# A change to a kernel

A Trainium2 kernel in raw Bass. Each change is traced through the code before it is run; then its result is given, and at the end why.

## The inputs

From the reference program:

~~~python
D_MODEL = 1024
BATCH = 1
SEQ = 512
DEPTH = 1
GRID_W = 64
CTX_LEN = 256
N_DA_HEADS = 4
DA_HEAD_DIM = 64
DA_V_DIM = 2 * DA_HEAD_DIM
QK_WIDTH = N_DA_HEADS * 2 * DA_HEAD_DIM
ATTN_WIDTH = N_DA_HEADS * DA_V_DIM
N_FOURIER_GROUPS = 4
FOURIER_GROUP_DIM = 128
FOURIER_WIDTH = N_FOURIER_GROUPS * FOURIER_GROUP_DIM
MIX_WIDTH = ATTN_WIDTH + FOURIER_WIDTH
IN_PROJ_WIDTH = 2 * QK_WIDTH + ATTN_WIDTH + FOURIER_WIDTH
ROPE_THETA = 10000.0
ROPE_AXIS_DIM = DA_HEAD_DIM // 2
Q_BLOCK = 128
N_GROUPS = 4
EXPERTS_PER_GROUP = 8
N_EXPERTS = N_GROUPS * EXPERTS_PER_GROUP
TOP_K = 2
D_EXPERT = 512
MOE_BLOCK = 128
N_MOD = 6
EPS = 1e-6
SB_HEADS = 8
SB_HEAD_DIM = 64
SB_WIDTH = SB_HEADS * SB_HEAD_DIM
SB_BLOCK = 128
GDN_HEADS = 4
GDN_HEAD_DIM = 128
GDN_WIDTH = GDN_HEADS * GDN_HEAD_DIM
GDN_CHUNK = 64
CONV_K = 4
SPLIT_SIZES = (3 * SB_WIDTH, SB_WIDTH, 3 * GDN_WIDTH, GDN_WIDTH, GDN_HEADS, GDN_HEADS, D_MODEL, D_MODEL)
_drawn_inputs = setup_inputs
def setup_inputs(seed=0):
    out = dict(first_inputs(seed))
    for name, value in second_inputs(seed + 1).items():
        if name != "x":
            out[name + "_2"] = value
    return out
def setup_inputs(seed=0):
    import zlib
    import numpy as np
    out = dict(_drawn_inputs(seed))
    spreads = {}
    factors = {'g_mix_norm': 7.408,
     'g_ffn_norm': 3.528,
     'lambda_q1': 8.0,
     'lambda_k1': 8.0,
     'lambda_k2': 36.392,
     'g_subln': 8.0,
     'b_router_group': 8.0,
     'b_router_expert': 6.302}
    for name, (base, spread) in spreads.items():
        noise = np.random.default_rng([zlib.crc32(name.encode()), seed]).standard_normal(out[name].shape)
        drawn = base * np.exp(spread * noise) if base else spread * noise
        out[name] = __import__('jax').numpy.asarray(drawn.astype(out[name].dtype))
    for name, factor in factors.items():
        out[name] = (out[name] * factor).astype(out[name].dtype)
    return out
~~~

## The kernel

This version passes the check below. Parts that the changes do not touch are left out, as marked.

~~~python
import math
from contextlib import ExitStack
import concourse.bass as bass
from concourse import mybir
import numpy as np
F32 = mybir.dt.float32
I32 = mybir.dt.int32
U32 = mybir.dt.uint32
ALU = mybir.AluOpType
ACT = mybir.ActivationFunctionType
AX = mybir.AxisListType
P = 128
D = 1024
KD = D // P
S = 512
NT = S // P
# ... lines 17 to 35 left out
B_MOE = 18
B_SECOND = B_MOE + 3 * NEXP
SECOND = ["q", "k", "v", "gate_s", "gk", "gv", "gq", "gate_g", "ms0", "w_branch_sb_2", "ms1", "mg0", "w_branch_gdn_2", "mg1"]
RING2 = 4
CLEARED = {"cs": 1, "qscale": 3, "qz": 5, "fill": 6, "xg": 9, "stage": 10, "wab": 11, "qs": 13, "state": 16}
BROADCAST = {"lambda": 1, "gt1": 3, "ffn": 11, "rbias": 12, "postb": 13}
def from_where(**counts):
    out, n = {}, 0
    for name, steps in counts.items():
        out[name] = n
        n += steps
    return out
RMS = from_where(rstd=1, orstd=H, rstd1=NT, rstd2=2 * NT, ors2=1, frs=NT)
SMALL_EXP = from_where(c_exp=1, lambda_exp=1, router_exp=2, alog_exp=1, dt_ln=1, beta_exp=1, egc=1)
TENSOR_STEP = from_where(mod_turned=1, wcs_mm=1, logits=1, ranks_mm=1, stage_turned=1, ab_mm=1, rows_turned=1)
VECTOR_STEP = from_where(modr_zero=1, silu_c=1, gains=2, wcs=2, normed=NT + NC, lambda_sums=2, chosen=1, slots=1, flag=1, row_numbers=1, prew=1, rows_zero=1, dt_abs=1, to_last=1)
NORMS = [("final", 0), ("final", 1), ("second", 0), ("final", 2), ("second", 1), ("final", 3), ("second", 2), ("second", 3)]
def at_norm(kind, q):
    return NORMS.index((kind, q)) + 1
def count_steps(kinds):
    out = {}
    for pair in range(2):
        for lv, group in kinds:
            for p in range(2):
                for kind in group:
                    key = (kind, 2 * pair + p) + ((lv,) if lv else ())
                    out[key] = len(out) + 1
    return out
SOLVE_MM = count_steps([(0, ["grow", "kk"]), (0, ["brow", "qk"]), (0, ["k", "v"]), (0, ["u0"])]
                       + [(lv, g) for lv in range(1, 6) for g in (["y"], ["t", "u"] if lv < 5 else ["u"])]
                       + [(0, ["u", "w"])])
SOLVE_DVE = count_steps([(0, ["dec", "egl", "half"]), (0, ["mt", "intra", "qe", "u0"]), (0, ["krhs", "kdec", "vrhs"]), (0, ["t0"])]
                        + [(lv, ["t", "u"] if lv < 5 else ["u"]) for lv in range(1, 6)] + [(0, ["w"])])
STICK_PLAN = []
for _h in range(8):
    for _what in ("z", "suffix", "attend"):
        STICK_PLAN.append((_what, _h))
# ... lines 73 to 79 stand in the diff
    f = np.float32
    out = {}
    row, col = np.meshgrid(np.arange(S // 64), np.arange(64), indexing="ij")
    pos = np.stack([row.reshape(-1), col.reshape(-1)], -1).astype(f)
    inv = (f(10000.0) ** (-np.arange(0, 32, 2, dtype=f) / f(32))).astype(f)
    ang = (pos[:, :, None] * inv).astype(f)
    ang = np.concatenate([ang, ang], -1).reshape(S, HD)
    two = np.concatenate([ang, ang], -1).T
    out["rope"] = np.ascontiguousarray(np.stack([np.cos(two), np.sin(two)], 1)).astype(f)
    rot = np.zeros((P, P), f)
    for m in range(P):
        b, r = m // 32 * 32, m % 32
        rot[b + (r + 16) % 32, m] = -1.0 if r < 16 else 1.0
    n = np.arange(S)
    w = 2 * np.pi * (np.outer(n, n) % S) / S
    norm = 1.0 / math.sqrt(S * P)
    seq = np.stack([np.cos(w) * norm, -np.sin(w) * norm], 0).astype(f)
    out["dft_seq"] = np.ascontiguousarray(seq.reshape(2, NT, P, S).transpose(2, 0, 1, 3))
    c = np.arange(P)
    w = 2 * np.pi * (np.outer(c, c) % P) / P
    i, j = np.meshgrid(np.arange(P), np.arange(P), indexing="ij")
    sq = {
        "ident": np.eye(P), "ones": np.ones((P, P)), "rot": rot, "cos": np.cos(w), "sin": np.sin(w),
        "before": (i < j), "neg_from": -1.0 * (i >= j), "neg_ones": -np.ones((P, P)),
        "causal": (i <= j) & (i // CHUNK == j // CHUNK),
    }
    for lv in range(6):
        b = 1 << lv
        sq[f"join{lv}"] = (j // (2 * b) == i // (2 * b)) & (j // b % 2 == 1) & (i // b % 2 == 0)
    out["squares"] = np.ascontiguousarray(np.stack([v.astype(f) for v in sq.values()], 1))
    r = np.zeros((P, 8, NEXP), f)
    r[:, 0, :] = np.arange(NEXP)
    r[:, 1, :NGRP] = np.arange(NGRP)
    for k in range(2):
        for q in range(NT):
            r[:, 2, k * NT + q] = 2 * (q * P + np.arange(P)) + k
    r[:, 3, 0] = (np.arange(P) // CAP).astype(np.int32).view(f)
# ... lines 117 to 120 left out
def program(nc, a, t, out, scratch):
    ctx = ExitStack()
    made = {}
    def sem(name):
        if name not in made:
            made[name] = ctx.enter_context(nc.semaphore(name))
        return made[name]
    with ctx:
        ring = ctx.enter_context(nc.sbuf_tensor("ring", [P, RING, BLK], F32))
# ... lines 130 to 252 left out
        ygo = at(9472, NT, 2, D)
# ... lines 254 to 287 left out
        state = at(20480, 2, H, P)
# ... lines 289 to 349 left out
            ins.then_inc(sem("act_chain"), 1)
            act.wait_ge(sem("act_chain"), act_count[0])
# ... lines 352 to 365 left out
                act.wait_ge(sem("o_mm"), i)
            nc.scalar.copy(prT.rearrange("p a b -> p (a b)"), banks(4, NKEY)).then_inc(sem("prT"), 1)
        def act_subln(act, h):
            act.wait_ge(sem("o_mm"), NT * (h + 1))
            for q in range(NT):
                act_link(act, nc.scalar.activation(oh[:, 0:P], ps[:, 6, q * P:(q + 1) * P], ACT.Square,
                                     accum_out=oss[:, q:q + 1]))
            act_link(act, nc.scalar.activation(oln, oss, ACT.Ln, scale=1.0 / P, bias=eps))
            nc.scalar.activation(orstd, oln, ACT.Exp, scale=-0.5).then_inc(sem("rms"), 1)
        @block_.sync
        def _(sp):
            def load(n, src):
                if n >= RING:
                    sp.wait_ge(sem("blocks_used"), n - RING + 1)
                dst = block(n) if src.shape[1] == KD else block4(n)
                sp.dma_start(dst, src).then_inc(sem(f"block_in_{n % RING}"), 16)
            for n, src in enumerate(before_moe()):
                if n == B_F:
                    sp.wait_ge(sem("ctx_in"), 16)
                load(n, src)
            with sp.Fori(0, NEXP // 2) as i:
                for u in range(2):
                    for w, src in enumerate(expert_weights(2 * i + u)):
                        s_ = 3 * u + w
                        sp.wait_ge(sem("blocks_used"), 6 * i + (B_MOE - RING + 1 + s_))
                        dst = ring[:, s_, :].rearrange("p (k n) -> p k n", k=src.shape[1])
                        sp.dma_start(dst, src).then_inc(sem(f"block_in_{s_}"), 16)
            sp.wait_ge(sem("vector_step"), VECTOR_STEP["flag"] + 1)
            more = sp.value_load(flag[0:1, 0:1], min_val=0, max_val=1)
            with sp.If(more > 0):
                with sp.Fori(1, ROUNDS) as r:
                    with sp.Fori(0, NEXP) as e:
                        n = NEXP * r + e - NEXP
                        sp.wait_ge(sem("blocks_used"), B_SECOND)
                        sp.wait_ge(sem("more_done"), n + 1)
                        for w, src in enumerate(expert_weights(e)):
                            sp.dma_start(ring[:, w, :].rearrange("p (k n) -> p k n", k=src.shape[1]), src).then_inc(sem("more_in"), 16)
# ... lines 403 to 410 stand in the diff
            for q in range(NT):
                sp.wait_ge(sem("out_ready"), q + 1)
                sp.dma_start(out[0, q * P:(q + 1) * P, :], yb[:, q, :]).then_inc(sem("out_sent"), 16)
            sp.wait_ge(sem("out_sent"), 16 * NT)
        @block_.gpsimd
        def _(pool):
            nc.gpsimd.memset(cs, 0.0).then_inc(sem("cleared"), 1)
            nc.gpsimd.memset(eps, EPS).then_inc(sem("cleared"), 1)
            nc.gpsimd.memset(qscale, -0.5 * math.log(P)).then_inc(sem("cleared"), 1)
            pool.wait_ge(sem("tables_in"), 144)
            nc.gpsimd.partition_broadcast(lamb.rearrange("p a b -> p (a b)"), lamv[0:1].rearrange("p a b -> p (a b)"), P).then_inc(sem("broadcast"), 1)
            pool.wait_ge(sem("mixf_mm"), H)
            for m in range(2):
                o = HD * (1 - m)
                nc.gpsimd.memset(qz[o:o + HD, :, m, :], 0.0).then_inc(sem("cleared"), 1)
            for i in range(H * NT):
                pool.wait_ge(sem("pr_scales"), i + 1)
                e1 = ex[:, i % 2, 1, :]
                nc.gpsimd.tensor_scalar(e1, e1, rz[:, 1:2], None, ALU.mult).then_inc(sem("map1_scaled"), 1)
            pool.wait_ge(sem("mod_rows"), 2)
            pool.wait_ge(sem("rotary_q"), 2 * H + H)
            for n in range(2):
                nc.gpsimd.partition_broadcast(gt1b[:, n * 512:n * 512 + 512], modr[32 * n:32 * n + 1, 1, :], P).then_inc(sem("broadcast"), 1)
                pool.wait_ge(sem("broadcast"), n + 2)
            pool.wait_ge(sem("mod_rows"), 3)
            pool.wait_ge(sem("mixa"), H)
            pool.wait_ge(sem("rows_in"), 96)
            flat = rowt.rearrange("p a b -> p (a b)")
            for dst, src in ((gffb, flat[0:1, 0:D]), (gfb, flat[0:1, D:2 * D])):
                nc.gpsimd.partition_broadcast(dst, src, P).then_inc(sem("broadcast"), 1)
            pool.wait_ge(sem("broadcast"), 5)
            for i, (dst, r, j) in enumerate(((gsb, 2, 0), (sh2b, 1, 2), (gt2b, 2, 2))):
                for n in range(2):
                    p0 = 32 * (j + n)
                    nc.gpsimd.partition_broadcast(dst[:, n * 512:n * 512 + 512], modr[p0:p0 + 1, r, :], P).then_inc(sem("broadcast"), 1)
                    pool.wait_ge(sem("broadcast"), 2 * i + n + 6)
            nc.gpsimd.memset(fill, NO_TOKEN).then_inc(sem("cleared"), 1)
# ... lines 448 to 483 left out
                pool.wait_ge(sem("rows_picked"), u + 1)
                gather(u)
            for u in range(2):
                scatter(u)
            with pool.Fori(0, NEXP // 2) as i:
                for u in range(2):
                    pool.wait_ge(sem("xg_turned"), 2 * i + (u + 1))
                    pool.wait_ge(sem(f"xg_in_{u}"), 16 * i + 16)
                    pool.wait_ge(sem("vector_step"), VECTOR_STEP["row_numbers"] + 1)
                    pick(ixr, 1, 2 * i + (u + 2), u)
                    pool.wait_ge(sem("rows_picked"), 4 * i + (2 * u + 3))
                    pool.sem_inc(sem("seen"), 1)
                    gather(u)
                    pool.wait_ge(sem(f"ye_out_{u}"), 16 * i + 16)
                    pool.wait_ge(sem("vector_step"), VECTOR_STEP["row_numbers"] + 1)
                    pick(ixw, 2, 2 * i + u, u)
                    pool.wait_ge(sem("rows_picked"), 4 * i + (2 * u + 4))
                    pool.wait_ge(sem("ye"), 2 * i + (u + 2))
                    pool.sem_inc(sem("seen"), 1)
                    scatter(u)
            for u in range(2):
                pool.wait_ge(sem(f"xg_in_{u}"), 16 * (NEXP // 2 + 1))
                pool.wait_ge(sem(f"ye_out_{u}"), 16 * (NEXP // 2 + 1))
            more = pool.value_load(flag[0:1, 0:1], min_val=0, max_val=1)
            with pool.If(more > 0):
                with pool.Fori(1, ROUNDS) as r:
                    with pool.Fori(0, NEXP) as e:
                        n = NEXP * r + e - NEXP
                        pick(ixr, 1, r * NEXP + e, 0)
                        pick(ixw, 2, r * NEXP + e, 0)
                        pool.wait_ge(sem("rows_picked"), 2 * n + (2 * NEXP + 4))
                        pool.sem_inc(sem("seen"), 1)
                        gather(0)
                        pool.wait_ge(sem("more_ye"), n + 2)
                        pool.sem_inc(sem("seen"), 1)
                        scatter(0)
                        pool.wait_ge(sem("ye_out_0"), 16 * n + 16 * (NEXP // 2 + 2))
# ... lines 521 to 527 stand in the diff
            for m in range(2):
                o = HD * (1 - m)
                pool.wait_ge(sem("cleared"), CLEARED["qs"] - 2 + m)
                nc.gpsimd.memset(qs.rearrange("p (c m) n -> p c m n", m=2)[o:o + HD, :, m, :], 0.0).then_inc(sem("cleared"), 1)
            def later_queries(x, signal):
                nc.gpsimd.affine_select(out=x[:, 0:P], in_=x[:, 0:P], compare_op=ALU.is_gt, fill=0.0, base=0,
                                        pattern=[[1, P]], channel_multiplier=-1).then_inc(sem(signal), 1)
            pool.wait_ge(sem("cleared"), CLEARED["qs"])
            for what, h in STICK_PLAN:
                for n, kb in enumerate(reversed(range(NT))):
                    if what == "z":
                        pool.wait_ge(sem("stick_sp"), 4 * h + n + 1)
                        later_queries(spz[kb], "sp_masked")
                    elif what == "suffix":
                        pool.wait_ge(sem("stick_probs"), 4 * h + n + 1)
                        later_queries(azz[kb], "probs_masked")
            causal = CAUSAL.unsqueeze(1).to_broadcast([P, NT, P])
            for pair in range(H // 2):
                for p in range(2):
                    h = 2 * pair + p
                    pool.wait_ge(sem("dec_exp"), h + 1)
                    nc.gpsimd.tensor_tensor(dec[:, p, :, :], dec[:, p, :, :], causal, ALU.mult).then_inc(sem("dec"), 1)
                for lv in range(1, 6):
                    for p in range(2):
                        n = (5 * pair + lv - 1) * 2 + p
                        pool.wait_ge(sem("solve_dve"), SOLVE_DVE["mt", 2 * pair + p])
                        if lv > 1:
                            pool.wait_ge(sem("solve_mm"), SOLVE_MM["y", 2 * pair + p, lv - 1])
                        nc.gpsimd.tensor_tensor(Mo[:, p, :, :], MT[:, p, :, :], JOIN[lv].unsqueeze(1).to_broadcast([P, NT, P]), ALU.mult)\
                            .then_inc(sem("mo"), 1)
            pool.wait_ge(sem("solve_mm"), SOLVE_MM["w", H - 1])
            nc.gpsimd.memset(state, 0.0).then_inc(sem("cleared"), 1)
            nc.gpsimd.memset(vE, 0.0).then_inc(sem("cleared"), 1)
            nc.gpsimd.memset(vO, 0.0).then_inc(sem("cleared"), 1)
            pool.wait_ge(sem("prow_in"), 16)
            nc.gpsimd.partition_broadcast(postb, prow[0:1, :], P).then_inc(sem("broadcast"), 1)
        @block_.scalar
        def _(act):
# ... lines 566 to 686 left out
            for kind, q in NORMS:
                ready, sums, logs, out_ = ("x2", ss, lnss, rstd) if kind == "final" else ("x3", ss3, ln3, rs3)
                act.wait_ge(sem(ready), q + 1)
                act_link(act, nc.scalar.activation(ygo[:, 0, 0, :], x1[:, q, :], ACT.Square, accum_out=sums[:, q:q + 1]))
# ... lines 691 to 756 left out
            def act_merge(f):
                if f % 4 < 3:
                    act.wait_ge(sem("merge_mm"), f + 1 - (f + 1) // 4)
                else:
                    act.wait_ge(sem("blocks_used"), B_SECOND + (9, 11)[f // 4])
                act_link(act, nc.scalar.activation(merged[:, f, :], bank(4 + 2 * (f % 2)), ACT.Exp, scale=-1.0))
                act_link(act, nc.scalar.activation(merged[:, f, :], merged[:, f, :], ACT.Ln, bias=ONES[:, 0:1]))
                nc.scalar.activation(merged[:, f, :], merged[:, f, :], ACT.Exp, scale=-1.0).then_inc(sem("merge_exp"), 1)
            def merge_at(*point):
                if point in MERGE_AT and MERGE_AT[point] % 3 == 2:
                    act_merge(MERGE_AT[point] // 3)
            for n in range(2 * H):
                src = (gk, gq)[n // H][:, n % H, :]
                act.wait_ge(sem("silu_done"), 16)
                if n >= 2:
                    act.wait_ge(sem("gss_mm"), n - 1)
                nc.scalar.activation(cu[:, n % 2, :], src, ACT.Square).then_inc(sem("gsq"), 1)
                if n >= 1:
                    act_norm(act, n - 1)
                merge_at("norm", n)
            act_norm(act, 2 * H - 1)
            act.wait_ge(sem("colsab"), 1)
            nc.scalar.activation(egc, colsab[:, :, 0, :], ACT.Exp).then_inc(sem("small_exp"), 1)
            for pair in range(H // 2):
                for p in range(2):
                    h = 2 * pair + p
                    act.wait_ge(sem("solve_mm"), SOLVE_MM["grow", h])
                    if pair:
                        act.wait_ge(sem("solve_dve"), SOLVE_DVE["qe", h - 2])
                    nc.scalar.activation(egrow[:, p, :], bank(2 * p), ACT.Exp).then_inc(sem("egrow"), 1)
                    act.wait_ge(sem("solve_dve"), SOLVE_DVE["dec", h])
                    d_ = dec[:, p, :, :].rearrange("p a b -> p (a b)")
                    nc.scalar.activation(d_, d_, ACT.Exp).then_inc(sem("dec_exp"), 1)
                for n in range(4):
                    merge_at("solve", pair, n)
                for lv in range(1, 6):
                    for p in range(2):
                        n = (5 * pair + lv - 1) * 2 + p
                        act.wait_ge(sem("solve_mm"), SOLVE_MM["y", 2 * pair + p, lv])
                        if lv > 1:
                            act.wait_ge(sem("solve_mm"), SOLVE_MM["u", 2 * pair + p, lv - 1])
                        nc.scalar.copy(Yl[:, p, :, :].rearrange("p a b -> p (a b)"), bank(2 * p + 1)).then_inc(sem("yl"), 1)
                for p in range(2):
# ... lines 800 to 805 stand in the diff
                act.wait_ge(sem("chunk_mm"), 3 * c + 3)
                nc.scalar.copy(og[o, c // 2, :], ps[o, 2 + c % 2, :]).then_inc(sem("og"), 1)
            act_merge(KD - 2)
            act_merge(KD - 1)
            act.wait_ge(sem("oss2"), NT)
            act_link(act, nc.scalar.activation(oln2, oss2, ACT.Ln, scale=1.0 / P, bias=eps))
            nc.scalar.activation(ors2, oln2, ACT.Exp, scale=-0.5).then_inc(sem("rms"), 1)
            act.wait_ge(sem("og_turned"), H)
            act.dma_start(prow[0:1, :], a["post_norm_w_2"]).then_inc(sem("prow_in"), 16)
            for n in range(KD, 2 * KD):
                f = n % KD
                if f % 4 < 3:
                    act.wait_ge(sem("merge_mm"), n + 1 - (n + 1) // 4)
                else:
                    act.wait_ge(sem("blocks_used"), B_SECOND + (9, 11, 12, 13)[n // 4])
                if n >= 2:
                    act.wait_ge(sem("merge_out"), n - 1)
                nc.scalar.activation(sig[:, n % 2, 0, :], bank(2 * (f % 4)), ACT.Exp, scale=-1.0).then_inc(sem("merge_exp"), 1)
            act.wait_ge(sem("merged"), KD)
            for q in range(NT):
                act.wait_ge(sem("y2_mm"), q + 1)
                act_link(act, nc.scalar.activation(junk, banks(4 * (q % 2), D), ACT.Square, accum_out=fss[:, q:q + 1]))
                act_link(act, nc.scalar.activation(fln[:, q:q + 1], fss[:, q:q + 1], ACT.Ln, scale=1.0 / D, bias=eps))
                nc.scalar.activation(frs[:, q:q + 1], fln[:, q:q + 1], ACT.Exp, scale=-0.5).then_inc(sem("rms"), 1)
        @block_.tensor
        def _(pe):
            def arrived(n):
                pe.wait_ge(sem(f"block_in_{n % RING}"), 16 * (n // RING + 1))
            def used(ins):
                return ins.then_inc(sem("blocks_used"), 1)
            def ada_round(blk, b):
                for j in range(4):
                    arrived(blk + j)
                for k in range(KD):
                    for j in range(4):
                        mm = pe.matmul(ps[32 * j:32 * j + 32, b, :], cs[:, k, :], block(blk + j)[:, k, :],
                                       start=k == 0, stop=k == KD - 1)
                        if k == KD - 1:
                            used(mm)
            pe.wait_ge(sem("vector_step"), VECTOR_STEP["silu_c"] + 1)
            ada_round(B_ADA0, 0)
            pe.wait_ge(sem("mod_rows"), 1)
            pe.wait_ge(sem("tables_in"), 144)
            for q in range(4):
# ... lines 850 to 1149 left out
                        pe.wait_ge(sem("merge_out"), f - 1)
# ... lines 1151 to 1165 left out
                        mm.then_inc(sem("merge_mm" if f % 4 < 3 else "blocks_used"), 1)
            def merge_at(*point):
                if point in MERGE_AT:
                    merge_piece(MERGE_AT[point])
            for n in range(2 * H):
# ... lines 1171 to 1174 left out
                merge_at("norm", n)
            pe.wait_ge(sem("gnormed"), 2 * H)
            for pair in range(H // 2):
# ... lines 1178 to 1189 left out
                merge_at("solve", pair, 0)
# ... lines 1191 to 1200 left out
                merge_at("solve", pair, 1)
# ... lines 1202 to 1213 left out
                merge_at("solve", pair, 2)
                for p in range(2):
                    h = 2 * pair + p
                    pe.wait_ge(sem("solve_dve"), SOLVE_DVE["u0", h])
                    pe.wait_ge(sem("solve_dve"), SOLVE_DVE["kdec", h])
                    for q in range(NT):
                        mm = pe.transpose(ps[:, 2 * p, q * P:(q + 1) * P], Um[:, p, q, :], IDENT)
                    mm.then_inc(sem("solve_mm"), 1)
                merge_at("solve", pair, 3)
                for lv in range(1, 6):
                    for p in range(2):
                        h = 2 * pair + p
                        n = (5 * pair + lv - 1) * 2 + p
                        pe.wait_ge(sem("solve_dve"), SOLVE_DVE[("t0", h) if lv == 1 else ("t", h, lv - 1)])
                        pe.wait_ge(sem("mo"), n + 1)
                        if lv == 1:
                            pe.wait_ge(sem("solve_dve"), SOLVE_DVE["vrhs", h])
                        else:
                            pe.wait_ge(sem("solve_dve"), SOLVE_DVE["u", h, lv - 1])
                        for q in range(NT):
                            mm = pe.matmul(ps[:, 2 * p + 1, q * P:(q + 1) * P], Mo[:, p, q, :], Tm[:, p, q, :], start=True, stop=True)
                        mm.then_inc(sem("solve_mm"), 1)
                    for p in range(2):
                        n = (5 * pair + lv - 1) * 2 + p
                        pe.wait_ge(sem("yl"), n + 1)
                        if lv < 5:
                            for q in range(NT):
                                mm = pe.matmul(ps[:, 2 * p, q * P:(q + 1) * P], Um[:, p, q, :], Yl[:, p, q, :], start=True, stop=True)
                            mm.then_inc(sem("solve_mm"), 1)
                        for q in range(NT):
                            mm = pe.matmul(ps[:, 2 * p + 1, q * P:(q + 1) * P], Yl[:, p, q, :], Um[:, p, q, :], start=True, stop=True)
                        mm.then_inc(sem("solve_mm"), 1)
                for p in range(2):
                    h = 2 * pair + p
                    pe.wait_ge(sem("solve_dve"), SOLVE_DVE["u", h, 5])
                    for q in range(NT):
                        mm = pe.matmul(ps[:, 2 * p, q * P:(q + 1) * P], Um[:, p, q, :], rhs[:, p, q, 0:P], start=True, stop=True)
                    mm.then_inc(sem("solve_mm"), 1)
# ... lines 1252 to 1257 stand in the diff
            for c in range(S // CHUNK):
                q = c // 2
                vp = (vE, vO)[c % 2]
                if c:
                    pe.wait_ge(sem("chunk_new"), 5 * c)
                for h in range(H):
                    mm = pe.matmul(ps[:, 0, h * P:(h + 1) * P], wT[:, h, q, :], state[:, c % 2, h, :], start=True, stop=True)
                mm.then_inc(sem("chunk_mm"), 1)
                merge_at("chunk", c)
                if c >= 2:
                    pe.wait_ge(sem("og"), c - 1)
                pe.wait_ge(sem("chunk_new"), 5 * c + 1)
                for h in range(H):
                    mm = pe.matmul(ps[:, 1, h * P:(h + 1) * P], gk[:, h, q * P:(q + 1) * P], vp[:, h * P:(h + 1) * P], start=True, stop=True)
                mm.then_inc(sem("chunk_mm"), 1)
                for h in range(H):
                    pe.matmul(ps[:, 2 + c % 2, h * P:(h + 1) * P], gq[:, h, q * P:(q + 1) * P], state[:, c % 2, h, :], start=True, stop=False)
                    mm = pe.matmul(ps[:, 2 + c % 2, h * P:(h + 1) * P], intra[:, h, q, :], vp[:, h * P:(h + 1) * P], start=False, stop=True)
                mm.then_inc(sem("chunk_mm"), 1)
            for n in range(len(MERGE_AT), 3 * KD):
                merge_piece(n)
            def gate2(f):
                if f >= 4:
                    pe.wait_ge(sem("merge_out"), KD + f - 3)
                elif f >= 2:
                    pe.wait_ge(sem("merge_out"), KD + f - 3)
                else:
                    pe.wait_ge(sem("og"), 2 * NT)
                if f % 4 == 0:
                    here(11 + 2 * (f // 4))
                by_feature(place2(11 + 2 * (f // 4)), f % 4, 2 * (f % 4)).then_inc(sem("merge_mm" if f % 4 < 3 else "blocks_used"), 1)
            def branch2(f):
                wb = ring[:, 12 % RING2, :].rearrange("p (k n) -> p k n", k=4)
                for k in range(4):
                    mm = pe.matmul(bank(2 * (f % 4) + 1), wb[:, k, f * P:(f + 1) * P], ogT[:, k, :], start=k == 0, stop=k == 3)
                mm.then_inc(sem("branch_mm" if f < KD - 1 else "blocks_used"), 1)
# ... lines 1294 to 1305 left out
                pe.wait_ge(sem("merge_out"), KD + f - 3)
# ... lines 1307 to 1320 left out
        def _(dve):
# ... lines 1322 to 1529 left out
                o = slice(64 * n, 64 * n + 64)
                link(nc.vector.tensor_copy(gt2s[o], gt2b[o, 512 * n:512 * n + 512]))
            dve.wait_ge(sem("xg_turned"), 1)
            rows_out(0)
            with dve.Fori(0, NEXP // 2) as i:
                for u in range(2):
                    dve.wait_ge(sem("gate_exp"), 2 * i + (u + 1))
                    hidden(u, 6 * i + 3 * u)
                    dve.wait_ge(sem("blocks_used"), 6 * i + (B_MOE + 3 * u + 2))
                    hidden_out(u)
                    dve.wait_ge(sem("xg_turned"), 2 * i + (u + 2))
                    rows_out(1 - u)
                    dve.wait_ge(sem("hidden_turned"), 2 * i + (u + 1))
                    hidden_turned(u)
                    dve.wait_ge(sem("blocks_used"), 6 * i + (B_MOE + 3 * u + 3))
                    dve.wait_ge(sem(f"ye_out_{u}"), 16 * i + 16)
                    result(u, "ye")
            more = dve.value_load(flag[0:1, 0:1], min_val=0, max_val=1)
            with dve.If(more > 0):
                with dve.Fori(0, (ROUNDS - 1) * NEXP) as n:
                    dve.wait_ge(sem("xg_turned"), n + (NEXP + 2))
                    rows_out(0)
                    dve.wait_ge(sem("gate_exp"), n + (NEXP + 1))
                    hidden(0, 3 * n + 3 * NEXP)
                    dve.wait_ge(sem("more_up"), n + 1)
                    hidden_out(0)
                    dve.wait_ge(sem("hidden_turned"), n + (NEXP + 1))
                    hidden_turned(0)
                    dve.wait_ge(sem("more_done"), n + 2)
                    result(0, "more_ye")
            def final_norm(q):
                dve.wait_ge(sem("rms"), RMS["rstd2"] + at_norm("final", q))
                nc.vector.scalar_tensor_tensor(out=x1[:, q, :], in0=x1[:, q, :], scalar=rstd[:, q:q + 1], in1=gfb,
                                               op0=ALU.mult, op1=ALU.mult).then_inc(sem("x3"), 1)
            def second_norm(q):
                dve.wait_ge(sem("rms"), RMS["rstd2"] + at_norm("second", q))
                nc.vector.tensor_scalar(h3[:, q, :], x1[:, q, :], rs3[:, q:q + 1], None, ALU.mult).then_inc(sem("h3"), 1)
# ... lines 1567 to 1573 stand in the diff
                    .then_inc(sem("x2"), 1)
                if q:
                    final_norm(q - 1)
                if q >= 2:
                    second_norm(q - 2)
            final_norm(NT - 1)
            second_norm(NT - 2)
            second_norm(NT - 1)
            for k in range(1, KD, 2):
                dve.wait_ge(sem("h3_turned"), k + 1)
                nc.vector.tensor_scalar(h3T[:, k, :], bank(k), prew[:, k:k + 1], None, ALU.mult).then_inc(sem("h3T_odd"), 1)
            def dve_z(h):
                for n, kb in enumerate(reversed(range(NT))):
                    dve.wait_ge(sem("stick_ln"), 4 * h + n + 1)
                    nc.vector.scalar_tensor_tensor(out=spz[kb], in0=bank(kb, S - kb * P), scalar=0.0, in1=ezz[kb],
                                                   op0=ALU.max, op1=ALU.add).then_inc(sem("stick_sp"), 1)
            def silu_end(f):
                dve.wait_ge(sem("silu_exp"), f + 1)
                x_ = cv[:, f % 2, :]
                link(nc.vector.tensor_scalar(x_, x_, 1.0, None, ALU.add))
                link(nc.vector.reciprocal(x_, x_))
                if f < 4:
                    tt(osb[:, f, :], bank(5 + f % 3), x_, ALU.mult).then_inc(sem("fill_out"), 1)
                    dve.wait_ge(sem("fill_out"), f + 1)
                elif f >= 16:
                    tt(gg[:, f - 16, :], bank(5 + f % 3), x_, ALU.mult).then_inc(sem("fill_out"), 1)
                    dve.wait_ge(sem("fill_out"), f + 1)
                else:
                    g_ = gdn[f // 4 - 1][:, f % 4, :]
                    link(tt(g_, g_, x_, ALU.mult))
                nc.vector.memset(tick, 0.0).then_inc(sem("silu_done"), 1)
                dve.wait_ge(sem("silu_done"), f + 1)
            def dve_fill(f):
                if f:
                    silu_end(f - 1)
                if 4 <= f < 16:
                    if f % 4 == 3:
# ... lines 1611 to 1658 left out
            def dve_merge(f):
                dve.wait_ge(sem("merge_exp"), f + 1)
                tt(merged[:, f, :], merged[:, f, :], bank(5 + 2 * (f % 2)), ALU.mult).then_inc(sem("merge_out"), 1)
            def merge_at(*point):
                if point in MERGE_AT and MERGE_AT[point] % 3 == 2:
                    dve_merge(MERGE_AT[point] // 3)
            dve.wait_ge(sem("tensor_step"), TENSOR_STEP["rows_turned"] + 1)
            nc.vector.tensor_copy(colsab, bank(1).rearrange("p (q c w) -> p q c w", q=NT, w=32)[:, :, 0:3, 0:H]).then_inc(sem("colsab"), 1)
            for n in range(2 * H):
# ... lines 1668 to 1670 left out
                merge_at("norm", n)
# ... lines 1672 to 1679 left out
            for pair in range(H // 2):
# ... lines 1681 to 1692 left out
                merge_at("solve", pair, 0)
# ... lines 1694 to 1698 left out
                    dve.wait_ge(sem("solve_mm"), SOLVE_MM["qk", h])
                    tt(intra[:, h, :, :], tiles(bank(2 * p + 1)), dec[:, p, :, :], ALU.mult).then_inc(sem("solve_dve"), 1)
                    tt(gq[:, h, :], gq[:, h, :], egrow[:, p, :], ALU.mult).then_inc(sem("solve_dve"), 1)
                    dve.wait_ge(sem("solve_dve"), SOLVE_DVE["mt", h])
                    link(tt(Um[:, p, :, :], MT[:, p, :, :], JOIN[0].unsqueeze(1).to_broadcast([P, NT, P]), ALU.mult))
                    nc.vector.scalar_tensor_tensor(out=Um[:, p, :, :], in0=Um[:, p, :, :], scalar=-1.0,
                                                   in1=IDENT.unsqueeze(1).to_broadcast([P, NT, P]), op0=ALU.mult, op1=ALU.add).then_inc(sem("solve_dve"), 1)
                merge_at("solve", pair, 1)
                for p in range(2):
                    h = 2 * pair + p
                    dve.wait_ge(sem("solve_mm"), SOLVE_MM["k", h])
                    tt(rhs[:, p, :, P:2 * P], tiles(bank(2 * p)), by_row(bg[:, :, h:h + 1]), ALU.mult).then_inc(sem("solve_dve"), 1)
                    tt(tiles(gk[:, h, :]), tiles(bank(2 * p)), by_row(colsab[:, :, 2, h:h + 1]), ALU.mult).then_inc(sem("solve_dve"), 1)
                    dve.wait_ge(sem("solve_mm"), SOLVE_MM["v", h])
                    tt(rhs[:, p, :, 0:P], tiles(bank(2 * p + 1)), by_row(colsab[:, :, 1, h:h + 1]), ALU.mult).then_inc(sem("solve_dve"), 1)
                merge_at("solve", pair, 2)
                for p in range(2):
                    dve.wait_ge(sem("solve_mm"), SOLVE_MM["u0", 2 * pair + p])
                    nc.vector.tensor_copy(Tm[:, p, :, :], tiles(bank(2 * p))).then_inc(sem("solve_dve"), 1)
                merge_at("solve", pair, 3)
                for lv in range(1, 6):
                    for p in range(2):
                        h = 2 * pair + p
                        if lv < 5:
                            dve.wait_ge(sem("solve_dve"), SOLVE_DVE[("t0", h) if lv == 1 else ("t", h, lv - 1)])
                            dve.wait_ge(sem("solve_mm"), SOLVE_MM["t", h, lv])
                            tt(Tm[:, p, :, :], Tm[:, p, :, :], tiles(bank(2 * p)), ALU.subtract).then_inc(sem("solve_dve"), 1)
                        dve.wait_ge(sem("solve_mm"), SOLVE_MM["u", h, lv])
                        if lv > 1:
                            dve.wait_ge(sem("solve_dve"), SOLVE_DVE["u", h, lv - 1])
                        tt(Um[:, p, :, :], Um[:, p, :, :], tiles(bank(2 * p + 1)), ALU.subtract).then_inc(sem("solve_dve"), 1)
                for p in range(2):
                    h = 2 * pair + p
                    dve.wait_ge(sem("solve_mm"), SOLVE_MM["w", h])
                    nc.vector.tensor_copy(wT[:, h, :, :], tiles(bank(2 * p + 1))).then_inc(sem("solve_dve"), 1)
            def square_sums(q):
                dve.wait_ge(sem("og"), 2 * q + 2)
# ... lines 1736 to 1741 stand in the diff
                vp = (vE, vO)[c % 2]
                dve.wait_ge(sem("chunk_mm"), 3 * c + 1)
                dve.wait_ge(sem("u"), H)
                tt(vp[o].rearrange("p (h n) -> p h n", h=H), gv[o].rearrange("p h (q n) -> p h q n", q=NT)[:, :, c // 2, :],
                   ps[o, 0, :].rearrange("p (h n) -> p h n", h=H), ALU.subtract).then_inc(sem("chunk_new"), 1)
                dve.wait_ge(sem("chunk_mm"), 3 * c + 2)
                if c:
                    dve.wait_ge(sem("chunk_new"), 5 * c)
                for h in range(H):
                    nc.vector.scalar_tensor_tensor(out=state[:, (c + 1) % 2, h, :], in0=state[:, c % 2, h, :], scalar=egl[:, h, c:c + 1],
                                                   in1=ps[:, 1, h * P:(h + 1) * P], op0=ALU.mult, op1=ALU.add).then_inc(sem("chunk_new"), 1)
                merge_at("chunk", c)
                if c % 2 and c >= 3:
                    square_sums((c - 3) // 2)
            dve_merge(KD - 2)
            dve_merge(KD - 1)
            square_sums(NT - 1)
            dve.wait_ge(sem("rms"), RMS["ors2"] + 1)
            for q in range(NT):
                link(tt(tiles(og[:, q, :]), tiles(og[:, q, :]), ors2[:, 4 * q:4 * q + 4].unsqueeze(2).to_broadcast([P, H, P]), ALU.mult))
                tt(og[:, q, :], og[:, q, :], gg[:, q, :], ALU.mult).then_inc(sem("ogated"), 1)
            for h in range(H):
                dve.wait_ge(sem("og_turned"), h + 1)
                nc.vector.tensor_scalar(ogT[:, h, :], bank(2 * h + 1), gnw, None, ALU.mult).then_inc(sem("ogT"), 1)
            for n in range(KD, 2 * KD):
                f = n % KD
                dve.wait_ge(sem("merge_exp"), n + 1)
                s0, s1 = sig[:, n % 2, 0, :], sig[:, n % 2, 1, :]
                link(nc.vector.tensor_scalar(s1, s0, 1.0, None, ALU.add))
                link(nc.vector.reciprocal(s1, s1))
                if f < KD - 1:
                    dve.wait_ge(sem("branch_mm"), n)
                else:
                    dve.wait_ge(sem("blocks_used"), B_SECOND + 14)
                tt(s1, s1, bank(2 * (f % 4) + 1), ALU.mult).then_inc(sem("merge_out"), 1)
                dve.wait_ge(sem("merge_out"), n + 1)
                tt(merged[:, f, :], merged[:, f, :], s1, ALU.add).then_inc(sem("merged"), 1)
            dve.wait_ge(sem("broadcast"), BROADCAST["postb"])
            for q in range(NT):
                dve.wait_ge(sem("rms"), RMS["frs"] + q + 1)
                nc.vector.scalar_tensor_tensor(out=yb[:, q, :], in0=banks(4 * (q % 2), D), scalar=frs[:, q:q + 1], in1=postb,
                                               op0=ALU.mult, op1=ALU.mult).then_inc(sem("y_scaled"), 1)
                dve.wait_ge(sem("y_scaled"), q + 1)
                tt(yb[:, q, :], yb[:, q, :], x1[:, q, :], ALU.add).then_inc(sem("out_ready"), 1)
def kernel(**inputs):
    import concourse.bacc as bacc
    from concourse.bass_utils import run_bass_kernel_spmd
    nc = bacc.Bacc("TRN2", target_bir_lowering=False, num_devices=1)
    arrays, a, t = {}, {}, {}
    tables = constants()
    del tables["names"]
    for held, views, prefix in ((inputs, a, "in_"), (tables, t, "table_")):
        for name, value in held.items():
            value = np.ascontiguousarray(value)
            arrays[prefix + name] = value
# ... lines 1797 to 1806 left out
~~~

## The check

Each version is built for the chip and then run in the instruction-level simulator with its race detector on. The run must end, and the outputs must be finite and agree with the reference within bounds. A version can fail by a data race, a semaphore race, a deadlock, NaN or inf, wrong values, a read of memory that it has not written, or a refusal by the build. The simulator fills memory that was never written with NaN and refuses most reads of bytes that still belong to an earlier tile.

## Change 1, to the kernel above

~~~diff
--- before.py
+++ after.py
@@ -73,7 +73,7 @@
         if _what != "attend" or _h % 2 == 0:
             STICK_PLAN.append(("fill", sum(w == "fill" for w, _ in STICK_PLAN)))
 MERGE_AT = {point: n for n, point in enumerate(
-    [("norm", 0), ("norm", 3), ("norm", 6)] + [("solve", pair, n) for pair in range(2) for n in range(4)] + [("chunk", c) for c in range(8)])}
+    [("norm", n) for n in (1, 4, 6, 7)] + [("solve", pair, n) for pair in range(2) for n in range(4)] + [("state", 0)] + [("chunk", c) for c in range(8)])}
 COLS2 = {"q": 0, "k": 512, "v": 1024, "gate_s": 1536, "gq": 2048, "gk": 2560, "gv": 3072,
          "gate_g": 3584, "ab": 4096, "ms0": 4104, "ms1": 4616, "mg0": 5128, "mg1": 5640}
 def constants():
@@ -403,8 +403,8 @@
                 sp.wait_ge(sem("more_done"), (ROUNDS - 1) * NEXP + 1)
             for m, src in enumerate(second_weights()):
                 if m == 1:
-                    for n in range(2):
-                        sp.wait_ge(sem(f"y_in_{n}"), 32)
+                    for q in range(NT):
+                        sp.wait_ge(sem(f"y_in_{q}"), 16)
                 sp.wait_ge(sem("blocks_used"), B_SECOND + m - (RING if m < RING2 else RING2) + 1)
                 dst = ring[:, m % RING2, :].rearrange("p (k n) -> p k n", k=src.shape[1])
                 sp.dma_start(dst, src).then_inc(sem(f"block_in_{m % RING2}"), 16)
@@ -521,7 +521,7 @@
                         pool.wait_ge(sem("vector_step"), VECTOR_STEP["row_numbers"] + 1)
             y = scratch["y"].rearrange("(q p k c) n -> q p (k c n)", p=P, k=2, c=2)
             for q in range(NT):
-                pool.dma_start(ygo[:, q, :, :].rearrange("p k n -> p (k n)"), y[q]).then_inc(sem(f"y_in_{q // 2}"), 16)
+                pool.dma_start(ygo[:, q, :, :].rearrange("p k n -> p (k n)"), y[q]).then_inc(sem(f"y_in_{q}"), 16)
             pool.wait_ge(sem("x2"), NT)
             nc.gpsimd.memset(wab, 0.0).then_inc(sem("cleared"), 1)
             pool.wait_ge(sem("x3"), NT)
@@ -800,6 +800,7 @@
                     h = 2 * pair + p
                     act.wait_ge(sem("solve_mm"), SOLVE_MM["u", h])
                     nc.scalar.copy(gv[:, h, :], bank(2 * p)).then_inc(sem("u"), 1)
+            merge_at("state", 0)
             for c in range(S // CHUNK):
                 o = slice(CHUNK * (c % 2), CHUNK * (c % 2) + CHUNK)
                 merge_at("chunk", c)
@@ -1252,6 +1253,7 @@
                     for q in range(NT):
                         mm = pe.matmul(ps[:, 2 * p + 1, q * P:(q + 1) * P], rhs[:, p, q, P:2 * P], Um[:, p, q, :], start=True, stop=True)
                     mm.then_inc(sem("solve_mm"), 1)
+            merge_at("state", 0)
             pe.wait_ge(sem("cleared"), CLEARED["state"])
             pe.wait_ge(sem("u"), H)
             pe.wait_ge(sem("solve_dve"), SOLVE_DVE["w", H - 1])
@@ -1567,7 +1569,7 @@
             dve.wait_ge(sem("tensor_step"), TENSOR_STEP["stage_turned"] + 1)
             nc.vector.tensor_copy(small[:, 200:256], ps[:, 7, 0:56]).then_inc(sem("vector_step"), 1)
             for q in range(NT):
-                dve.wait_ge(sem(f"y_in_{q // 2}"), 32)
+                dve.wait_ge(sem(f"y_in_{q}"), 16)
                 y0, y1 = ygo[:, q, 0, :], ygo[:, q, 1, :]
                 link(nc.vector.scalar_tensor_tensor(out=x1[:, q, :], in0=y0, scalar=wgt[:, 0, q:q + 1], in1=x1[:, q, :], op0=ALU.mult, op1=ALU.add))
                 nc.vector.scalar_tensor_tensor(out=x1[:, q, :], in0=y1, scalar=wgt[:, 1, q:q + 1], in1=x1[:, q, :], op0=ALU.mult, op1=ALU.add)\
@@ -1736,6 +1738,7 @@
                 link(tt(ogs, og[:, q, :], og[:, q, :], ALU.mult))
                 nc.vector.tensor_reduce(oss2[:, 4 * q:4 * q + 4], ogs.rearrange("p (h n) -> p h n", h=H), AX.X, ALU.add).then_inc(sem("oss2"), 1)
                 dve.wait_ge(sem("oss2"), q + 1)
+            merge_at("state", 0)
             dve.wait_ge(sem("cleared"), CLEARED["state"])
             for c in range(S // CHUNK):
                 o = slice(CHUNK * (c % 2), CHUNK * (c % 2) + CHUNK)
~~~

### Trace

1. The hunks in order.
 - `MERGE_AT`: the norm points go from (0, 3, 6) to (1, 4, 6, 7), and a point `("state", 0)` is added between the solve and chunk points. This touches the piece numbering, PSUM banks 4 to 7, `merged`, `merge_mm`, `merge_exp`, `merge_out` and `blocks_used`.
 - Sync: the waits go from two of 32 on `y_in_0/1` to four of 16 on `y_in_0..3`.
 - Pool: the four y loads each increment their own `y_in_{q}`.
 - Scalar, Tensor: `merge_at("state", 0)` is added before the chunk loop.
 - Vector: the wait per q becomes `y_in_{q}` of 16, and `merge_at("state", 0)` is added before the `cleared` wait.

2. The y loads. Each of `y_in_0..3` receives one DMA, `.then_inc(sem(f"y_in_{q}"), 16)`. Vector waits 16 before reading `ygo[:, q]`. The Trainium skill's page on DMA says that only the full 16 means all data has landed, and that a semaphore shared by two DMAs in flight is the risky form. Here each semaphore has one DMA, so 16 is exact. Sync waits for all four before block m == 1, the same set as the two waits of 32 covered. `sem(name)` creates the names on demand. Two more semaphores are made; the total of names cannot be counted with lines left out. No printed line outside the diff uses `y_in_`.

3. Piece numbering. Before: 3 + 8 + 8 = 19 points, pieces 0..18. After: 4 + 8 + 1 + 8 = 21 points, pieces 0..20. The new table is:
 - norm 1, 4, 6, 7: pieces 0, 1, 2, 3
 - solve pair 0: 4, 5, 6, 7
 - solve pair 1: 8, 9, 10, 11
 - state: 12
 - chunks 0..7: 13..20
 
 Scalar and Vector act where `MERGE_AT[point] % 3 == 2`: piece 2 (f0, norm 6), 5 (f1, solve 0,1), 8 (f2, solve 1,0), 11 (f3, solve 1,3), 14 (f4, chunk 1), 17 (f5, chunk 4), 20 (f6, chunk 7).

4. Does PE still issue each piece once? `for n in range(len(MERGE_AT), 3 * KD)` is now 21..23, so with 0..20 in the table all 24 pieces appear once. That loop adapts to the table's length.

5. Can the earlier positions deadlock? The printed `pe.wait_ge(sem("merge_out"), f - 1)` guards the bank reuse.
 - f2 starts at piece 6 and needs 1, given by f0 at norm 6.
 - f3 starts at piece 9 and needs 2, given by f1 at solve 0,1.
 - f4 starts at piece 12, the state point, and needs 3, given by f2 at solve 1,0.
 - f5 starts at piece 15, chunk 2, and needs 4, given by f3 at solve 1,3.
 - f6 starts at piece 18, chunk 5, and needs 5, given by f4 at chunk 1.
 - f7 starts at piece 21 and needs 6, given by f5 at chunk 4.
 
 Each producer is at an earlier point. Scalar's chunk 7 waits `merge_mm` >= 7 - 7 // 4 = 6, the count after f0, f1, f2, f4, f5, f6; PE issues piece 20 inside chunk 7 after its first group, and does not need Scalar's `og` of chunk 7 there. No cycle shows. The body of `merge_piece` and the norm code on PE are left out, so their bank use at norm 1, 4 and 7 cannot be closed here.

6. The state point itself. Piece 12 has 12 % 3 = 0, so Scalar and Vector do nothing at `merge_at("state", 0)`; only PE issues the piece. Its banks are f4's, `4 + 2 * (f % 2)` = 4 and 5, and the waits on `merge_out` 3 cover f2's readers.

7. Do Scalar and Vector, like PE, adapt to the new length? After the chunk loop both have fixed tails: `act_merge(KD - 2)`, `act_merge(KD - 1)` and `dve_merge(KD - 2)`, `dve_merge(KD - 1)`, with KD = 8, so f6 and f7. In the old table the last finishing piece was 17 (f5), so f6 and f7 were exactly what was left. In the new table piece 20 at chunk 7 already runs `act_merge(6)` and `dve_merge(6)`. No hunk alters the tails. f6 therefore runs twice on both engines.

8. Follow the doubled work with numbers. `merge_exp` is 6 after f5.
 - Scalar, chunk 7: first `act_merge(6)` writes `merged[:, 6, :]` and brings `merge_exp` to 7. Then it waits `chunk_mm` >= 24 and copies `og`.
 - Scalar, tail: second `act_merge(6)` waits `merge_mm` >= 6, already met, then writes `merged[:, 6, :]` from bank 4 again, reaching `merge_exp` 8. `act_merge(7)` makes it 9.
 - Vector, chunk 7: `dve_merge(6)` waits `merge_exp` >= 7 and does `tt(merged[:, f, :], merged[:, f, :], bank(5 + ...))`, `merge_out` 7.
 - Vector, tail: `dve_merge(6)` waits 7 again, already met, and multiplies the same bytes once more.

9. Does anything order Scalar's second write with Vector's first multiply? Scalar's only waits between are `chunk_mm` 24, `act_chain` and `merge_mm` 6. `chunk_mm` 24 follows PE's wait on `chunk_new` >= 5 * 7 + 1 = 36, which is Vector's `vp` write at the start of its chunk 7. The multiply comes after the four state updates, later than 36. So nothing holds Scalar back from `merged[:, 6, :]` while Vector reads and writes it. In the other direction, Vector's tail multiply waits only for 7, while Scalar's second pass signals 8. These accesses are unordered on every schedule: a data race.

10. Other consequences. PE's `gate2(2)` writes bank 4 after `merge_out` >= 8 + 2 - 3 = 7, which the first `dve_merge(6)` meets, while Scalar's second pass may still be reading bank 4. `dve_merge(7)` waits `merge_exp` >= 8, now met by f6's repeat, so `merged[:, 7, :]` is multiplied before its sigmoid is ordered. For n = 8, Vector waits `merge_exp` >= 9, met by `act_merge(7)` rather than by the write of `sig[:, 0, 0, :]`. Each is a later fault of the same off-by-one. Extra increments only loosen waits, so no hang follows.

11. Weighing. The y semaphores and the PE placement hold where printed. The certain fault is the repeated f6 merge: the table grew past piece 20 while the fixed tails stayed. The first meeting is Scalar's second Exp into `merged[:, 6, :]` against Vector's multiply of the same bytes, which the race detector should report before the wrong values or early `sig` reads matter. The forecast is a data race.

Verdict before the run: it fails with a data race (chance of passing: 3 in 100).

### Result

The version failed with a data race.

~~~text
RaceCondition: Single-core race (core 0)
WRITE(ring) without proper synchronization with prior op WRITE(ring) which is DVE instruction #848, but this WRITE is only synchronized with DVE instructions through #843.
Prior Instruction I-6008 : DVE TensorTensor wait:S[merge_exp]>=7 out=[dt.float32@ring_set+23552:[[24576, 128], [1, 512]]] in=[dt.float32@ring_set+23552:[[24576, 128], [1, 512]], dt.float32@ps_set+2560:[[4096, 128], [1, 512]]] op=AluOpType.mult  update:S[merge_out]++1
Current Instruction I-1755 : ACT Activation wait:S[merge_mm]>=6 out=[dt.float32@ring_set+23552:[[24576, 128], [1, 512]]] in=[dt.float32@ps_set+2048:[[4096, 128], [1, 512]], 0, -1, 0] func=ActivationFunctionType.Exp  update:S[act_chain]++1
~~~

## Trying a fix

Steps 7 and 9 found this. I-6008 is Vector's first f6 multiply (`merge_exp` 7); I-1755 is Scalar's second f6 Exp (`merge_mm` 6). Both access `ring_set+23552`. DVE #843 fits the `vp` write and #848 the multiply. Both fixed f6 calls must go.

~~~diff
--- before.py
+++ after.py
@@ -807,5 +807,4 @@
                 act.wait_ge(sem("chunk_mm"), 3 * c + 3)
                 nc.scalar.copy(og[o, c // 2, :], ps[o, 2 + c % 2, :]).then_inc(sem("og"), 1)
-            act_merge(KD - 2)
             act_merge(KD - 1)
             act.wait_ge(sem("oss2"), NT)
@@ -1757,5 +1756,4 @@
                 if c % 2 and c >= 3:
                     square_sums((c - 3) // 2)
-            dve_merge(KD - 2)
             dve_merge(KD - 1)
             square_sums(NT - 1)
~~~

Piece 20 alone now finishes f6, and the tails finish f7. `merge_exp` and `merge_out` reach 7 and then 8 before the second half, so its n + 1 waits fit again. The left-out body of `merge_piece` remains a risk for banks 6 and 7 at norm 7, but the failing run reached the end of the chunks without a report there. A fault hidden in the second half is possible but unlikely. Chance of passing: 91 in 100.

The patched version passed the check.

By the code, f6 and f7 now each merge once per engine and the counts of the second half fit again, and the pass agrees with this; the patched version was not run on a chip. It cures the fault, adds no wait and gives up nothing of the change. The y semaphores and the moved norm points passed only together with the rest. The tails stay fixed: they fit 21 to 23 points, so another table length needs them recounted.

## Why change 1 failed

The deciding rule comes from the code: each f is merged exactly once per engine, so a tail must start where the table stops. Before the change the last finishing piece in the table was 17, so the tails gave f6 its only merge, and Vector's wait for `merge_exp` f + 1 ordered it.

By the Trainium skill's architecture overview, engines run in parallel and meet only through semaphores, so the missing order could give wrong values on a chip. Scalar's repeated Exp could overwrite the product, or Vector's second multiply could run before the new sigmoid.

The trace in hindsight. The forecast of a data race was right. Steps 7 and 9 decided it.

Step 11 is false in "the table grew past piece 20": 21 points number pieces 0 to 20, so it grew to piece 20.

Steps 2 and 5 left open what rests on left-out lines. The patched version keeps the same merge points and y semaphores, so the doubts on norm 1, 4 and 7 and on the semaphore total are settled for the check only.

The further faults of step 10 are absent from the patched version, because the second pass over f6, with its read of bank 4 and its surplus increments, is gone. No message reports them, and whether `gate2(2)` can run so early also rests on left-out lines of PE.

To carry over. When a table of interleave points grows, recount which pieces the table now finishes and compare them with every fixed tail on each engine. A tail that adapts on one engine (`range(len(MERGE_AT), 3 * KD)` on PE) says nothing for the others.
